# A change to a kernel

A Trainium2 kernel in Tile. Each change is traced through the code before it is run; then its result is given, and at the end why.

## The inputs

From the reference program:

~~~python
D_MODEL = 1024
BATCH = 1
SEQ = 1024
DEPTH = 1
MIX_WIDTH = D_MODEL
A_HEADS = 8
A_KV_HEADS = 2
A_GROUP = A_HEADS // A_KV_HEADS
B_HEADS = 8
HEAD_DIM = MIX_WIDTH // (A_HEADS + B_HEADS)
A_WIDTH = A_HEADS * HEAD_DIM
A_KV_WIDTH = A_KV_HEADS * HEAD_DIM
B_WIDTH = B_HEADS * HEAD_DIM
PROJ_WIDTH = A_WIDTH + 2 * A_KV_WIDTH + 3 * B_WIDTH
WINDOW = 128
BLOCK = 128
GRID_W = 64
NA_ROWS_MAX = 8
NA_COLS = 16
T5_BUCKETS = 32
T5_MAX_DIST = 128
PEER_HEADS = 8
PEER_N_KEYS = 128
PEER_N_EXPERTS = PEER_N_KEYS * PEER_N_KEYS
PEER_TOPK = 16
PEER_QDIM = 256
PEER_CHUNK = 128
ALPHA = (2 * DEPTH) ** 0.25
BETA = (8 * DEPTH) ** -0.25
LN_EPS = 1e-5
NEG = -1e30
kernel_name = 'hymba_window_natten_peer_deepnorm'
_first_inputs = setup_inputs
_narrow_inputs = setup_inputs
~~~

The reference program's inputs, by name, type and shape:

~~~text
x: float32 [1, 1024, 1024]
w_in: float32 [1, 1024, 2304]
w_o: float32 [1, 1024, 1024]
attn_sink: float32 [1, 8]
na_rpb: float32 [1, 8, 15, 31]
t5_table: float32 [32, 8]
gnorm_a: float32 [1, 512]
gnorm_b: float32 [1, 512]
ln1_g: float32 [1, 1024]
ln1_b: float32 [1, 1024]
ln2_g: float32 [1, 1024]
ln2_b: float32 [1, 1024]
peer_wq: float32 [1, 1024, 2048]
peer_keys: float32 [1, 8, 2, 128, 128]
peer_u: float32 [1, 16384, 1024]
peer_v: float32 [1, 16384, 1024]
~~~

## The kernel

This version passes the check below.

~~~python
import math
from contextlib import ExitStack
import numpy as np
import concourse.bass as bass
import concourse.tile as tile
from concourse import mybir
from concourse._compat import with_exitstack
from concourse.masks import make_identity
F32 = mybir.dt.float32
F32R = mybir.dt.float32r
BF16 = mybir.dt.bfloat16
I32 = mybir.dt.int32
U32 = mybir.dt.uint32
AF = mybir.ActivationFunctionType
OP = mybir.AluOpType
AX = mybir.AxisListType
PSUM = bass.MemoryType.PSUM
P = 128
S = 1024
D = 1024
KT = D // P
NT = S // P
NEG = -1e30
BIG = -3.0e38
ALPHA = 2.0 ** 0.25
EPS = 1e-5
NE = 16384
TOPK = 16
WIDTHS = [TOPK // (a + 1) for a in range(8)]
OFFS = [sum(WIDTHS[:a]) for a in range(8)]
NCAND = sum(WIDTHS) + 8
NB = 1
GBUF = 4
ND = 5
NG = NT - ND
DN = ND * P
GC = 32
NS = 3
ZP = 0.0
ZA = [2, 3, 3]
EG = 4
GACT = 4
SB = 2
KB = 5
WB = 3
PORD = [8, 0, 1, 2, 3, 13, 9, 4, 10, 5, 11, 6, 12, 7, 14, 15, 16, 17]
START = OFFS + list(range(NCAND - 8, NCAND))
def bcast_rows(ap, n):
    return bass.AP(tensor=ap.tensor, offset=ap.offset, ap=[[0, P], [1, n]])
@with_exitstack
def trunk(ctx, tc, x, xt, wqk, wo, gn, sink, biasa, biasb, ln, wq, keyst, uv, ut, vt, out):
    nc = tc.nc
    f = lambda ap: ap.bitcast(F32)
    const = ctx.enter_context(tc.tile_pool(name="const", bufs=1))
    ident = const.tile([P, P], F32, name="ident")
    make_identity(nc, ident)
    ones = const.tile([P, P], F32, name="ones")
    nc.vector.memset(ones, 1.0)
    eps = const.tile([P, 1], F32, name="eps")
    nc.vector.memset(eps, EPS)
    iota = const.tile([P, P], F32, name="iota")
    nc.gpsimd.iota(iota, pattern=[[1, P]], base=0, channel_multiplier=0,
                   allow_small_or_imprecise_dtypes=True)
    wrow = const.tile([P, TOPK - 1], F32, name="wrow")
    for a in range(1, TOPK):
        nc.vector.memset(wrow[:, a - 1:a], float(START[a] - START[a - 1]))
    sk = const.tile([P, 8], F32, name="sk")
    nc.scalar.dma_start(sk, bcast_rows(sink, 8))
    gnc = const.tile([P, KT], F32, name="gnc")
    nc.scalar.dma_start(gnc, gn)
    lnt = const.tile([P, 2, D], F32, name="lnt")
    def load_ln(g):
        for i in range(2):
            nc.scalar.dma_start(lnt[:, i, :], bcast_rows(ln[2 * g + i], D))
    def split(hi, lo, raw, lo_eng=None):
        cp = nc.scalar.copy(hi, raw)
        nc.vector.tensor_sub(lo, raw, f(hi))
        return cp
    def mm3(ps, wh, wl, mh, ml, first, last):
        nc.tensor.matmul(ps, wh, mh, start=first, stop=False)
        nc.tensor.matmul(ps, wh, ml, start=False, stop=False)
        nc.tensor.matmul(ps, wl, mh, start=False, stop=last)
    def layer_norm(dst, r, small, tmp):
        st = small.tile([P, 2, 6], F32, name="st")
        for j in range(2):
            nc.vector.bn_stats(st[:, j, :], r[:, j * 512:(j + 1) * 512])
        mv = small.tile([P, 2], F32, name="mv")
        nc.vector.bn_aggr(mv, st)
        rs = small.tile([P, 2], F32, name="rs")
        nc.scalar.activation(rs[:, 0:1], mv[:, 1:2], AF.Sqrt, bias=eps, scale=1.0)
        nc.vector.reciprocal(rs[:, 0:1], rs[:, 0:1])
        nc.vector.scalar_tensor_tensor(tmp, r, mv[:, 0:1], lnt[:, 0, :], op0=OP.subtract, op1=OP.mult)
        nc.vector.scalar_tensor_tensor(dst, tmp, rs[:, 0:1], lnt[:, 1, :], op0=OP.mult, op1=OP.add)
    qd = tc.dram_tile([16, 3, 64, S], F32, name="qd")
    kd = tc.dram_tile([10, 2, 64, S], F32, name="kd")
    xs = tc.dram_tile([NT, P, D], F32, name="xs")
    wqd = tc.dram_tile([16, 2, P, KT, P], F32, name="wqd")
    xd = tc.dram_tile([2, P, KT, DN], F32, name="xd")
    gs = tc.dram_tile([NS * P // GC * P * P * GC, 1], F32, name="gs")
    gd = tc.dram_tile([(ND - NS) * P // GC, P, P, GC], F32, name="gd")
    rt = ctx.enter_context(tc.tile_pool(name="route", bufs=1))
    eidx = {t: rt.tile([P, P], I32, name=f"eidx{t}") for t in range(ND, NT)}
    gate = {t: rt.tile([P, P], F32, name=f"gate{t}") for t in range(ND, NT)}
    def chunks(n):
        m = -(-n // 512)
        return [(j * n // m, n // m) for j in range(m)]
    def top16(vals, idx, src, pool, n):
        tmp = pool.tile([P, P], F32, name="t16")
        nc.vector.max(vals[:, 0:8], src)
        nc.vector.max_index(idx[:, 0:8], vals[:, 0:8], src)
        nc.vector.match_replace(tmp[:, :n], vals[:, 0:8], src, BIG)
        nc.vector.max(vals[:, 8:16], tmp[:, :n])
        nc.vector.max_index(idx[:, 8:16], vals[:, 8:16], tmp[:, :n])
    zero = const.tile([P, 256], F32, name="zero")
    nc.vector.memset(zero, 0.0)
    pc = const.tile([P, 2], I32, name="pc")
    nc.gpsimd.iota(pc, pattern=[[0, 2]], base=0, channel_multiplier=1)
    base = const.tile([P, NS + 1], F32, name="base")
    nc.vector.tensor_scalar(pc[:, 0:1], pc[:, 0:1], GC - 1, None, op0=OP.bitwise_and)
    nc.vector.tensor_scalar(pc[:, 1:2], pc[:, 1:2], P - GC, None, op0=OP.bitwise_and)
    nc.vector.tensor_copy(base[:, 0:1], pc[:, 0:1])
    nc.vector.tensor_copy(base[:, NS:], pc[:, 1:2])
    nc.vector.scalar_tensor_tensor(base[:, 0:1], base[:, NS:], float(P * P), base[:, 0:1], op0=OP.mult, op1=OP.add)
    for t in range(1, NS):
        nc.vector.tensor_scalar(base[:, t:t + 1], base[:, 0:1], float(t * P * P * P), None, op0=OP.add)
    cleared = []
    added = {}
    ZN = 8
    owed = [0.0]
    zt = P * P // (256 * ZN)
    gz = gs.rearrange("(z p n c) one -> z p n (c one)", z=NS * zt, p=P, c=256)
    SYNC = mybir.DependencyInfo(mybir.DependencyClass.Sync, mybir.DependencyReason.DATA)
    def clear(after, n):
        owed[0] += n
        while owed[0] >= 1 and len(cleared) < NS * zt:
            owed[0] -= 1
            st = nc.scalar.dma_start(gz[len(cleared)], zero[:, None, :].to_broadcast([P, ZN, 256]))
            tc.add_manual_dep(st.ins, after.ins.name, SYNC, reason="pace")
            cleared.append(st.ins)
    def scatter(t, h, idx, g):
        new = []
        for k in range(h * TOPK, (h + 1) * TOPK):
            st = nc.gpsimd.indirect_dma_start(
                out=gs, out_offset=bass.IndirectOffsetOnAxis(ap=idx[:, k:k + 1], axis=0),
                in_=g[:, k:k + 1], in_offset=None, compute_op=OP.add)
            before = added[t, h - 1] if h else cleared[t * zt:(t + 1) * zt]
            tc.declare_no_dep(st.ins, group="gates", keep=before, reason="other tokens, or other experts of a token")
            for b in before:
                tc.add_manual_dep(st.ins, b.name, SYNC, reason="gates of the head before")
            tc.add_to_no_dep_group("gates", st.ins)
            new.append(st.ins)
        added[t, h] = new
    def decode(idx, g, sv, iv, pool, t=None):
        s2 = sv.rearrange("p (h two) k -> p h two k", two=2)
        fi = pool.tile([P, 8, 2, TOPK], F32, name="fi", bufs=1)
        nc.vector.tensor_copy(fi, iv.rearrange("p (h two) k -> p h two k", two=2))
        cv = pool.tile([P, 8, NCAND], F32, name="cv", bufs=1)
        for a in range(8):
            w = WIDTHS[a]
            nc.vector.tensor_tensor(cv[:, :, OFFS[a]:OFFS[a] + w], s2[:, :, 1, 0:w],
                                    s2[:, :, 0, a:a + 1].to_broadcast([P, 8, w]), OP.add)
        nc.vector.tensor_tensor(cv[:, :, NCAND - 8:], s2[:, :, 0, 8:16],
                                s2[:, :, 1, 0:1].to_broadcast([P, 8, 8]), OP.add)
        fs = pool.tile([P, 8, TOPK], F32, name="fs", bufs=1)
        pos = pool.tile([P, 8, TOPK], U32, name="pos", bufs=1)
        for h in range(8):
            top16(fs[:, h, :], pos[:, h, :], cv[:, h, :], pool, NCAND)
        pf = pool.tile([P, 8, TOPK], F32, name="pf", bufs=1)
        nc.vector.tensor_copy(pf, pos)
        dlt = pool.tile([P, 8, TOPK - 1], F32, name="dlt", bufs=1)
        nc.vector.tensor_sub(dlt, fi[:, :, 0, 1:], fi[:, :, 0, 0:TOPK - 1])
        nc.vector.scalar_tensor_tensor(dlt, dlt, 64.0, wrow[:, None, :].to_broadcast([P, 8, TOPK - 1]),
                                       op0=OP.mult, op1=OP.add)
        big = pool.tile([P, 8, 8, TOPK], F32, name="big", bufs=1)
        ef = pool.tile([P, 8, TOPK], F32, name="ef", bufs=1)
        e2 = pool.tile([P, 8, TOPK], F32, name="e2", bufs=1)
        bsum = big.rearrange("p a h k -> p h k a")
        nc.vector.tensor_scalar(big[:, 0, :, :], fi[:, :, 0, 0:1].to_broadcast([P, 8, TOPK]), 64.0, None, op0=OP.mult)
        for a in range(1, TOPK):
            nc.vector.scalar_tensor_tensor(big[:, a % 8, :, :], pf, START[a] - 0.5,
                                           dlt[:, :, a - 1:a].to_broadcast([P, 8, TOPK]), op0=OP.is_ge, op1=OP.mult)
            if a % 8 == 7:
                nc.vector.tensor_reduce(ef if a == 7 else e2, bsum, AX.X, OP.add)
        nc.vector.tensor_add(ef, ef, e2)
        ei = pool.tile([P, 2, 8 * TOPK], I32, name="ei", bufs=1)
        e0 = ef.rearrange("p h k -> p (h k)")
        nc.vector.tensor_copy(ei[:, 0, :], e0)
        nc.vector.tensor_scalar(ei[:, 1, :], ei[:, 0, :], 63, None, op0=OP.bitwise_and)
        nc.vector.tensor_scalar(ei[:, 0, :], ei[:, 0, :], 6, 7, op0=OP.logical_shift_right, op1=OP.logical_shift_left)
        of = pool.tile([P, 2, 8, TOPK], F32, name="of", bufs=1)
        nc.vector.tensor_copy(of.rearrange("p a h k -> p a (h k)"), ei)
        nc.vector.tensor_sub(pf, pf, of[:, 1])
        for b in range(TOPK):
            nc.vector.scalar_tensor_tensor(big[:, b % 8, :, :], pf, float(b),
                                           fi[:, :, 1, b:b + 1].to_broadcast([P, 8, TOPK]),
                                           op0=OP.is_equal, op1=OP.mult)
            if b % 8 == 7:
                nc.vector.tensor_reduce(ef if b == 7 else e2, bsum, AX.X, OP.add)
        nc.vector.tensor_add(ef, ef, e2)
        if t is None:
            nc.vector.tensor_add(idx.rearrange("p (h k) -> p h k", h=8), ef, of[:, 0])
        else:
            nc.vector.tensor_scalar(ef, ef, float(P * GC), base[:, t:t + 1], op0=OP.mult, op1=OP.add)
            nc.vector.scalar_tensor_tensor(idx.rearrange("p (h k) -> p h k", h=8), of[:, 0], GC / P, ef,
                                           op0=OP.mult, op1=OP.add)
        gv = g.rearrange("p (h k) -> p h k", h=8)
        nc.vector.tensor_tensor(gv, fs, fs[:, :, 0:1].to_broadcast([P, 8, TOPK]), OP.subtract)
        nc.scalar.activation(g, g, AF.Exp)
        gs = pool.tile([P, 8], F32, name="gs")
        nc.vector.tensor_reduce(gs, gv, AX.X, OP.add)
        nc.vector.reciprocal(gs, gs)
        nc.vector.tensor_mul(gv, gv, gs[:, :, None].to_broadcast([P, 8, TOPK]))
    late = ExitStack()
    with ExitStack() as att:
        kvp = att.enter_context(tc.tile_pool(name="kvp", bufs=1))
        v = kvp.tile([P, NT, 640], F32, name="v")
        ac = att.enter_context(tc.tile_pool(name="ac", bufs=1))
        qp = att.enter_context(tc.tile_pool(name="qp", bufs=2))
        kp = att.enter_context(tc.tile_pool(name="kp", bufs=KB))
        wop = att.enter_context(tc.tile_pool(name="wop", bufs=2))
        sp = att.enter_context(tc.tile_pool(name="sp", bufs=6))
        bp = att.enter_context(tc.tile_pool(name="bp", bufs=4))
        tp = att.enter_context(tc.tile_pool(name="tp", bufs=5))
        yp = att.enter_context(tc.tile_pool(name="yp", bufs=1))
        xp1 = att.enter_context(tc.tile_pool(name="xp1", bufs=2))
        small = att.enter_context(tc.tile_pool(name="small", bufs=4))
        ps_s = att.enter_context(tc.tile_pool(name="ps_s", bufs=SB, space=PSUM))
        ps_t = att.enter_context(tc.tile_pool(name="ps_t", bufs=2, space=PSUM))
        ps_y = att.enter_context(tc.tile_pool(name="ps_y", bufs=1, space=PSUM))
        x1 = {}
        pj = ExitStack()
        xp = pj.enter_context(tc.tile_pool(name="xp", bufs=1))
        wp = pj.enter_context(tc.tile_pool(name="wp", bufs=2))
        pp = pj.enter_context(tc.tile_pool(name="pp", bufs=1, space=PSUM))
        def load_w(src):
            raw = wp.tile([P, KT, P], F32, name="wraw", bufs=WB)
            nc.sync.dma_start(raw, src)
            hi = wp.tile([P, KT, P], F32R, name="whi", bufs=WB)
            lo = wp.tile([P, KT, P], F32R, name="wlo", bufs=WB)
            split(hi, lo, raw)
            return hi, lo
        def project(half):
            o = half * 512
            ts = slice(4 * half, 4 * half + 4)
            xs_ = []
            first = load_w(wqk[PORD[0]])
            for k in range(KT):
                raw = wp.tile([P, 512], F32, name="xraw", bufs=3)
                (nc.scalar if half == 0 and k % 2 else nc.sync).dma_start(raw, xt[:, k, o:o + 512])
                xh = xp.tile([P, 512], F32R, name=f"xh{k}")
                xl = xp.tile([P, 512], F32R, name=f"xl{k}")
                split(xh, xl, raw)
                xs_.append((xh, xl))
            for n, c in enumerate(PORD):
                hi, lo = first if n == 0 else load_w(wqk[c])
                ps = pp.tile([P, 512], F32, name="pq", bufs=2)
                for k, (xh, xl) in enumerate(xs_):
                    mm3(ps, hi[:, k, :], lo[:, k, :], xh, xl, k == 0, k == KT - 1)
                if c < 13:
                    sh = wp.tile([P, 512], F32R, name="sh")
                    sl = wp.tile([P, 512], F32R, name="sl")
                    if c < 8:
                        sc = wp.tile([P, 512], F32, name="qo")
                        nc.scalar.activation(sc, ps, AF.Copy, scale=0.125)
                    else:
                        sc = ps
                    last = split(sh, sl, sc)
                    for i, m in ((0, sh), (2 if c < 8 else 1, sl)):
                        if c < 4:
                            g0 = 4 * (c // 2) + c % 2
                            dst = qd[g0:g0 + 3:2, i, :, o:o + 512]
                        elif c < 8:
                            dst = qd[2 * c:2 * c + 2, i, :, o:o + 512]
                        else:
                            dst = kd[2 * (c - 8):2 * (c - 8) + 2, i, :, o:o + 512]
                        nc.scalar.dma_start(dst, f(m))
                    if c < 8:
                        nc.scalar.dma_start(qd[g0:g0 + 3:2, 1, :, o:o + 512] if c < 4 else qd[2 * c:2 * c + 2, 1, :, o:o + 512], f(sh))
                else:
                    va = wp.tile([P, 512], F32, name="qo")
                    last = nc.scalar.copy(va, ps)
                    pt = pp.tile([P, 4, P], F32, name="pv")
                    for j in range(4):
                        nc.tensor.transpose(pt[:, j, :], va[:, j * P:(j + 1) * P], ident)
                    nc.vector.tensor_copy(v[:, ts, (c - 13) * P:(c - 12) * P], pt)
                if half == 1:
                    clear(last, ZP)
        def softmax(s, n, negm, den, h):
            return nc.scalar.activation(s[:, :n], s[:, :n], AF.Exp, bias=negm[:, h:h + 1], scale=1.0,
                                        accum_out=den[:, h:h + 1])
        def finish(y, yn, half, rd):
            rx = yp.tile([P, 4, 2, 64], F32, name="rx")
            nc.scalar.copy(rx, rd[:, :, :, None].to_broadcast([P, 4, 2, 64]))
            pt = ps_t.tile([P, 4, P], F32, name="pt")
            for i in range(4):
                nc.tensor.transpose(pt[:, i, :], rx[:, i].rearrange("p e d -> p (e d)"), ident)
            rb = yp.tile([P, 4, P], F32, name="rb")
            nc.scalar.copy(rb, pt)
            yv = yn[:, 4 * half:4 * half + 4, :]
            nc.vector.tensor_mul(yv, y, rb)
            nc.scalar.activation(rb, yv, AF.Square)
            ss = ps_t.tile([P, 4, P], F32, name="pt")
            for i in range(4):
                nc.tensor.matmul(ss[:, 0, :], ones, rb[:, i, :], start=(i == 0), stop=(i == 3))
            rr = yp.tile([P, P], F32, name="rr", bufs=2)
            nc.scalar.activation(rr, ss[:, 0, :], AF.Sqrt, bias=eps, scale=1.0 / 512.0)
            nc.vector.reciprocal(rr, rr)
            for i in range(4):
                nc.vector.scalar_tensor_tensor(yv[:, i, :], yv[:, i, :], gnc[:, 4 * half + i:4 * half + i + 1], rr,
                                               op0=OP.mult, op1=OP.mult)
        evac = [0]
        def attend(y, heads, ss, n, vrow, vcol, pairs):
            nch = (n + P - 1) // P
            pts = []
            for j in range(nch):
                w = min(P, n - j * P)
                pt = ps_t.tile([P, 4, P], F32, name="pt")
                for i, h in enumerate(heads):
                    nc.tensor.transpose(pt[:w, i, :], ss[h][:, j * P:j * P + w], ident)
                pT = tp.tile([P, 4, P], F32, name="pT")
                evac[0] += 1
                if evac[0] % 3:
                    nc.scalar.copy(pT[:w], pt[:w])
                else:
                    nc.vector.tensor_copy(pT[:w], pt[:w])
                pts.append((w, pT))
            for grp in pairs:
                for j, (w, pT) in enumerate(pts):
                    for part, c0, src, dst in grp:
                        nc.tensor.matmul(y[64 * part:64 * part + 64, dst], v[:w, vrow + j, c0:c0 + 64],
                                         pT[:w, src, :], start=(j == 0), stop=(j == nch - 1))
        def att_steps(t):
            tok = slice(t * P, (t + 1) * P)
            def load_q(grp):
                qq = qp.tile([P, 4, P], F32R, name="qq")
                ql = qp.tile([64, 4, P], F32R, name="ql")
                grp = qd[4 * grp:4 * grp + 4, :, :, tok].rearrange("h i p n -> (i p) h n")
                nc.sync.dma_start(f(qq), grp[0:P])
                nc.sync.dma_start(f(ql), grp[P:])
                return qq, ql
            def load_k(hd, k0, n):
                kk = kp.tile([P, 576], F32R, name="kk")
                nc.sync.dma_start(f(kk[:, :n]), kd[hd, :, :, k0:k0 + n].rearrange("i p n -> (i p) n"))
                return kk
            def scores(ps, q, i, kk, cols):
                qq, ql = q
                nc.tensor.matmul(ps, qq[:, i, :], kk[:, cols], start=True, stop=False)
                nc.tensor.matmul(ps, ql[:, i, :], kk[0:64, cols], start=False, stop=True)
            blocks = [m for m in (t - 1, t, t + 1) if 0 <= m < NT]
            n = P * len(blocks)
            k0 = blocks[0] * P
            c0 = 0 if t > 0 else P
            mx = small.tile([P, 8], F32, name="mx")
            den = small.tile([P, 8], F32, name="den")
            negm = small.tile([P, 8], F32, name="negm")
            es = small.tile([P, 8], F32, name="es")
            hv = lambda a: a.rearrange("p (g i) -> p g i", g=2)
            ka = [load_k(g, k0, n) for g in range(2)]
            for hb in range(2):
                ss = {}
                q = load_q(hb)
                for i in (2 * hb, 2 * hb + 1):
                    for g in range(2):
                        ps = ps_s.tile([P, 512], F32, name="ps")
                        scores(ps[:, :n], q, 2 * g + i - 2 * hb, ka[g], slice(0, n))
                        h = 4 * g + i
                        bt = bp.tile([P, 576], F32, name="bt")
                        nc.sync.dma_start(bt[:, :n], biasa[:, h, c0:c0 + n])
                        s = sp.tile([P, 576], F32, name="s")
                        ss[h] = s
                        nc.vector.tensor_tensor_reduce(s[:, :n], ps[:, :n], bt[:, :n], 1.0, sk[:, h:h + 1],
                                                       OP.add, OP.max, mx[:, h:h + 1])
                if hb == 0:
                    yield
                    yn = yp.tile([P, 8, P], F32, name="yn", bufs=2)
                    y = ps_y.tile([P, 4, P], F32, name="y")
                i0 = 2 * hb
                sl = lambda a: hv(a)[:, :, i0:i0 + 2]
                nc.vector.tensor_scalar_mul(sl(negm), sl(mx), -1.0)
                nc.vector.tensor_sub(sl(es), sl(sk), sl(mx))
                nc.scalar.activation(sl(es), sl(es), AF.Exp)
                heads = [i0, i0 + 1, 4 + i0, 5 + i0]
                for h in heads:
                    last = softmax(ss[h], n, negm, den, h)
                clear(last, ZA[t] if t < len(ZA) else 0)
                nc.vector.tensor_add(sl(den), sl(den), sl(es))
                nc.vector.reciprocal(sl(den), sl(den))
                attend(y, heads, ss, n, blocks[0], None,
                       [[(g, 64 * g, slice(2 * g, 2 * g + 2), slice(i0, i0 + 2)) for g in range(2)]])
            finish(y, yn, 0, den.rearrange("p (g i) -> p i g", g=2))
            if t < 2 or t > 5:
                n, hw, k0 = 512, 256, 0 if t < 2 else 512
            else:
                n, hw, k0 = 576, 288, (t - 2) * P
            mx = small.tile([P, 8], F32, name="mx")
            mx2 = small.tile([P, 8], F32, name="mx2")
            den = small.tile([P, 8], F32, name="den")
            negm = small.tile([P, 8], F32, name="negm")
            y = ps_y.tile([P, 4, P], F32, name="y")
            for hb in range(2):
                h0 = 4 * hb
                heads = list(range(h0, h0 + 4))
                ss = {}
                q = load_q(2 + hb)
                for i in (2 * hb, 2 * hb + 1):
                    for e in range(2):
                        h = 2 * i + e
                        kk = load_k(2 + h, k0, n)
                        bt = bp.tile([P, 576], F32, name="bt")
                        nc.sync.dma_start(bt, biasb[t, h])
                        s = sp.tile([P, 576], F32, name="s")
                        ss[h] = s
                        for j in range(2):
                            js = slice(j * hw, (j + 1) * hw)
                            ps = ps_s.tile([P, 512], F32, name="ps")
                            scores(ps[:, :hw], q, h - h0, kk, js)
                            nc.vector.tensor_tensor_reduce(s[:, js], ps[:, :hw], bt[:, js], 1.0,
                                                           mx2[:, h:h + 1] if j else BIG, OP.add, OP.max,
                                                           (mx if j else mx2)[:, h:h + 1])
                nc.vector.tensor_scalar_mul(negm[:, h0:h0 + 4], mx[:, h0:h0 + 4], -1.0)
                for h in heads:
                    last = softmax(ss[h], n, negm, den, h)
                clear(last, ZA[t] if t < len(ZA) else 0)
                nc.vector.reciprocal(den[:, h0:h0 + 4], den[:, h0:h0 + 4])
                attend(y, heads, ss, n, k0 // P, None,
                       [[(h % 2, P + 64 * h, h - h0, h // 2) for h in (h0 + 2 * i, h0 + 2 * i + 1)] for i in range(2)])
            finish(y, yn, 1, den.rearrange("p (i e) -> p i e", e=2))
            yns[t] = yn
        yns = {}
        def att_out(t0):
            tiles = (t0, t0 + 1)
            rs_ = []
            for t in tiles:
                r = xp1.tile([P, D], F32, name="x1")
                nc.sync.dma_start(r, x[t * P:(t + 1) * P, :])
                rs_.append(r)
            for j in range(2):
                js = slice(j * 512, (j + 1) * 512)
                pm = [ps_s.tile([P, 512], F32, name="ps") for _ in tiles]
                for k in range(0, KT, 2):
                    w = wop.tile([P, 2, 512], F32, name="wo")
                    nc.sync.dma_start(w, wo[:, k:k + 2, js])
                    for i in range(2):
                        for n, t in enumerate(tiles):
                            nc.tensor.matmul(pm[n], yns[t][:, k + i, :], w[:, i, :], start=(k + i == 0),
                                             stop=(k + i == KT - 1))
                for n, t in enumerate(tiles):
                    nc.vector.scalar_tensor_tensor(rs_[n][:, js], rs_[n][:, js], ALPHA, pm[n], op0=OP.mult, op1=OP.add)
            for n, t in enumerate(tiles):
                r = rs_[n]
                layer_norm(r, r, small, r)
                nc.sync.dma_start(xs[t], r)
                x1[t] = r
        steps = {}
        def att_head(t):
            steps[t] = att_steps(t)
            next(steps[t])
        def att_main(t):
            for _ in steps[t]:
                pass
        project(0)
        load_ln(0)
        att_head(0)
        att_main(0)
        att_head(1)
        att_main(1)
        att_out(0)
        project(1)
        pj.close()
        rs = late.enter_context(tc.tile_pool(name="rs", bufs=2, side="right"))
        r1 = att.enter_context(tc.tile_pool(name="r1", bufs=1))
        rw = att.enter_context(tc.tile_pool(name="rw", bufs=2))
        rb = att.enter_context(tc.tile_pool(name="rb", bufs=2))
        ps_q = att.enter_context(tc.tile_pool(name="ps_q", bufs=1, space=PSUM))
        ps_r = att.enter_context(tc.tile_pool(name="ps_r", bufs=4 - SB, space=PSUM))
        def route(pr):
            tiles = (2 * pr, 2 * pr + 1)
            th = r1.tile([P, KT, 2 * P], F32R, name="th")
            tl = r1.tile([P, KT, 2 * P], F32R, name="tl")
            for n, t in enumerate(tiles):
                tok = slice(n * P, (n + 1) * P)
                for q in range(2):
                    pt = ps_q.tile([P, 4, P], F32, name="pq")
                    for j in range(4):
                        k = 4 * q + j
                        nc.tensor.transpose(pt[:, j, :], x1[t][:, k * P:(k + 1) * P], ident)
                    nc.scalar.copy(th[:, 4 * q:4 * q + 4, tok], pt)
                    nc.vector.tensor_sub(tl[:, 4 * q:4 * q + 4, tok], pt, f(th[:, 4 * q:4 * q + 4, tok]))
                if t < ND:
                    nc.scalar.dma_start(xd[0, :, :, t * P:(t + 1) * P], f(th[:, :, tok]))
                    nc.scalar.dma_start(xd[1, :, :, t * P:(t + 1) * P], f(tl[:, :, tok]))
            stop_ = {t: rs.tile([P, 16, TOPK], F32, name="stop", bufs=4) for t in tiles}
            itop = {t: rs.tile([P, 16, TOPK], U32, name="itop", bufs=4) for t in tiles}
            for c in range(16):
                if pr == 0 and c % 4 == 0:
                    raw = r1.tile([P, P, GC], F32, name="stage").rearrange("p a c -> p (a c)")
                    raw = raw.rearrange("p (n k c) -> p n k c", n=4, k=KT)
                    nc.sync.dma_start(raw, wq[c:c + 4].rearrange("n p k c -> p n (k c)"))
                kt = rw.tile([P, P], F32, name="kt")
                nc.sync.dma_start(kt, keyst[:, c, :])
                hi = rw.tile([P, KT, P], F32R, name="qhi")
                lo = rw.tile([P, KT, P], F32R, name="qlo")
                if pr == 0:
                    split(hi, lo, raw[:, c % 4])
                    nc.gpsimd.dma_start(wqd[c, 0], f(hi))
                    nc.gpsimd.dma_start(wqd[c, 1], f(lo))
                else:
                    nc.sync.dma_start(f(hi), wqd[c, 0])
                    nc.sync.dma_start(f(lo), wqd[c, 1])
                ps = ps_q.tile([P, 4, P], F32, name="pq").rearrange("p a b -> p (a b)")[:, :2 * P]
                for k in range(KT):
                    nc.tensor.matmul(ps, hi[:, k, :], th[:, k, :], start=(k == 0), stop=False)
                    nc.tensor.matmul(ps, hi[:, k, :], tl[:, k, :], start=False, stop=False)
                    nc.tensor.matmul(ps, lo[:, k, :], th[:, k, :], start=False, stop=(k == KT - 1))
                q = rw.tile([P, 2 * P], F32, name="q")
                nc.scalar.copy(q, ps)
                pc = ps_q.tile([P, 4, P], F32, name="pq")
                for n in range(2):
                    nc.tensor.matmul(pc[:, n, :], q[:, n * P:(n + 1) * P], kt, start=True, stop=True)
                sc = rw.tile([P, 2, P], F32, name="sc")
                nc.scalar.copy(sc, pc[:, 0:2, :])
                for n, t in enumerate(tiles):
                    top16(stop_[t][:, c, :], itop[t][:, c, :], sc[:, n, :], rs, P)
            dense = []
            for t in tiles:
                if t >= ND:
                    decode(eidx[t], gate[t], stop_[t], itop[t], rs)
                    continue
                idx = rs.tile([P, P], I32, name="idxd", bufs=4)
                g = rs.tile([P, P], F32, name="gated", bufs=4)
                decode(idx, g, stop_[t], itop[t], rs, t if t < NS else None)
                (dense if t < NS else todo).append((t, idx, g))
            for h in range(8):
                for t, idx, g in dense:
                    scatter(t, h, idx, g)
        todo = []
        def build(n):
            for t, idx, g in todo[:n]:
                ij = rb.tile([P, 2, P], F32, name="ij", bufs=1)
                tmp = rb.tile([P, 2, P], I32, name="ijt", bufs=1)
                nc.vector.tensor_scalar(tmp[:, 0, :], idx, 7, None, op0=OP.logical_shift_right)
                nc.vector.tensor_scalar(tmp[:, 1, :], idx, 127, None, op0=OP.bitwise_and)
                nc.vector.tensor_copy(ij, tmp)
                pt = ps_r.tile([P, 4, P], F32, name="pr")
                nc.tensor.transpose(pt[:, 0, :], ij[:, 0, :], ident)
                nc.tensor.transpose(pt[:, 1, :], ij[:, 1, :], ident)
                nc.tensor.transpose(pt[:, 2, :], g, ident)
                tt = rb.tile([P, 3, P], F32, name="tt", bufs=1)
                nc.scalar.copy(tt, pt[:, 0:3, :])
                for q in range(P // GC):
                    stage = r1.tile([P, P, GC], F32, name="stage")
                    for s in range(GC // 4):
                        ps = ps_r.tile([P, 4, P], F32, name="pr")
                        pi = rb.tile([P, 4, P], F32, name="pi")
                        tok0 = q * GC + s * 4
                        io4 = iota[:, None, :].to_broadcast([P, 4, P])
                        nc.vector.tensor_tensor(pi, io4, tt[:, 0, tok0:tok0 + 4, None].to_broadcast([P, 4, P]),
                                                OP.is_equal)
                        qj = rb.tile([P, 4, P], F32, name="qj")
                        if s % 4 < GACT:
                            nc.vector.tensor_tensor(qj, io4, tt[:, 1, tok0:tok0 + 4, None].to_broadcast([P, 4, P]),
                                                    OP.is_equal)
                        for c in range(4):
                            tok = tok0 + c
                            if s % 4 < GACT:
                                nc.scalar.activation(qj[:, c, :], qj[:, c, :], AF.Copy, scale=tt[:, 2, tok:tok + 1])
                            else:
                                nc.vector.tensor_scalar(qj[:, c, :], iota, tt[:, 1, tok:tok + 1],
                                                        tt[:, 2, tok:tok + 1], op0=OP.is_equal, op1=OP.mult)
                            nc.tensor.matmul(ps[:, c, :], qj[:, c, :], pi[:, c, :], start=True, stop=True)
                        nc.scalar.copy(stage[:, :, 4 * s:4 * s + 4].rearrange("p i c -> p c i"), ps)
                    nc.sync.dma_start(gd[(t - NS) * (P // GC) + q], stage)
            del todo[:n]
        att_head(2)
        route(0)
        att_main(2)
        att_head(3)
        att_main(3)
        att_head(4)
        att_out(2)
        att_main(4)
        route(1)
        att_head(5)
        att_main(5)
        build(1)
        att_head(6)
        att_out(4)
        att_main(6)
        route(2)
        att_head(7)
        att_main(7)
        build(1)
        att_out(6)
        route(3)
        build(9)
    late.close()
    dx = ctx.enter_context(tc.tile_pool(name="dx", bufs=1))
    dh = dx.tile([P, KT, DN], F32R, name="dh")
    dl = dx.tile([P, KT, DN], F32R, name="dl")
    nc.sync.dma_start(f(dh), xd[0])
    nc.sync.dma_start(f(dl), xd[1])
    x1p = ctx.enter_context(tc.tile_pool(name="x1p", bufs=2, side="right"))
    x1 = {}
    load_ln(1)
    gp = ctx.enter_context(tc.tile_pool(name="gp", bufs=GBUF, side="right"))
    ga = ctx.enter_context(tc.tile_pool(name="ga", bufs=1, side="right"))
    sm = ctx.enter_context(tc.tile_pool(name="sm", bufs=2))
    def residual_ln(t, r, tmp):
        layer_norm(tmp, r, sm, r)
        nc.sync.dma_start(out[t * P:(t + 1) * P, :], tmp)
    def gather_gen():
        for t in range(ND, NT):
            acc = ga.tile([P, D], F32, name="acc")
            x1[t] = x1p.tile([P, D], F32, name="xg")
            nc.scalar.dma_start(x1[t], xs[t])
            hh = ga.tile([P, P], F32, name="hh", bufs=2)
            for b in range(P // NB):
                tiles = []
                for k in range(b * NB, (b + 1) * NB):
                    u = gp.tile([P, 2 * D], F32, name="uv")
                    nc.gpsimd.indirect_dma_start(out=u, out_offset=None, in_=uv,
                                                 in_offset=bass.IndirectOffsetOnAxis(ap=eidx[t][:, k:k + 1], axis=0))
                    nc.vector.scalar_tensor_tensor(u[:, 0:D], u[:, 0:D], 1.0, x1[t], op0=OP.mult, op1=OP.mult,
                                                   accum_out=hh[:, k:k + 1])
                    tiles.append((k, u))
                sl = slice(b * NB, (b + 1) * NB)
                nc.scalar.activation(hh[:, sl], hh[:, sl], AF.Gelu)
                nc.vector.tensor_mul(hh[:, sl], hh[:, sl], gate[t][:, sl])
                for k, u in tiles:
                    if k == 0:
                        nc.vector.tensor_scalar_mul(acc, u[:, D:], hh[:, 0:1])
                    else:
                        nc.vector.scalar_tensor_tensor(acc, u[:, D:], hh[:, k:k + 1], acc, op0=OP.mult, op1=OP.add)
                if b == P // NB - 1:
                    nc.vector.scalar_tensor_tensor(acc, x1[t], ALPHA, acc, op0=OP.mult, op1=OP.add)
                    residual_ln(t, acc, x1[t])
                yield
    gen = gather_gen()
    total = NG * P // NB
    done = [0]
    def pump(n):
        while n > 0 and done[0] < total:
            next(gen)
            done[0] += 1
            n -= 1
    dn = ctx.enter_context(tc.tile_pool(name="dn", bufs=2))
    ph = ctx.enter_context(tc.tile_pool(name="ph", bufs=1, space=PSUM))
    RES = 3
    po = [ph.tile([P, 2, 512], F32, name=f"po{c}") for c in range(RES)]
    facc = [dx.tile([P, 2, 512], F32, name=f"facc{c}") for c in range(RES, ND)]
    hch = chunks(DN)
    gt = {}
    prev = []
    gv = gs.rearrange("(q j i c) one -> q j i (c one)", j=P, i=P, c=GC)
    def load_g(g):
        gt[g] = dn.tile([P, DN // GC, EG, GC], F32, name="gt")
        sl = slice(g * EG, (g + 1) * EG)
        ns = NS * P // GC
        ld = nc.sync.dma_start(gt[g][:, 0:ns], gv[:, :, sl, :].rearrange("q j i c -> j q i c"))
        for t in range(NS):
            for b in added[t, 7]:
                tc.add_manual_dep(ld.ins, b.name, SYNC, reason="gates of every head")
        if NS < ND:
            nc.sync.dma_start(gt[g][:, ns:], gd[:, :, sl, :].rearrange("q j i c -> j q i c"))
    def hstage(e, pend):
        raw = dn.tile([P, KT, P], F32, name="raw", bufs=3)
        nc.sync.dma_start(raw, ut[e])
        uh = dn.tile([P, KT, P], F32R, name="uh")
        ul = dn.tile([P, KT, P], F32R, name="ul")
        split(uh, ul, raw)
        gl = dn.tile([P, DN], F32, name="gl")
        for j, (o, n) in enumerate(hch):
            ps = ph.tile([P, 512], F32, name="h")
            for k in range(KT):
                mm3(ps[:, :n], uh[:, k, :], ul[:, k, :], dh[:, k, o:o + n], dl[:, k, o:o + n], k == 0, k == KT - 1)
            nc.scalar.activation(gl[:, o:o + n], ps[:, :n], AF.Gelu)
            if j == 0 and pend is not None:
                vres(*pend)
        glv = gl.rearrange("p (q c) -> p q c", c=GC)
        nc.vector.tensor_mul(glv, glv, gt[e // EG][:, :, e % EG, :])
        ah = dn.tile([P, DN], F32R, name="ah", bufs=3)
        al = dn.tile([P, DN], F32R, name="al", bufs=3)
        split(ah, al, gl)
        raw = dn.tile([P, D], F32, name="raw", bufs=3)
        nc.sync.dma_start(raw, vt[e * P:(e + 1) * P, :])
        vh = dn.tile([P, D], F32R, name="vh", bufs=3)
        vl = dn.tile([P, D], F32R, name="vl", bufs=3)
        split(vh, vl, raw)
        return ah, al, vh, vl
    def vmm(ps, c, j, a, first, last):
        ah, al, vh, vl = a
        cs, js = slice(c * P, (c + 1) * P), slice(j * 512, (j + 1) * 512)
        nc.tensor.matmul(ps, ah[:, cs], vh[:, js], start=first, stop=False)
        nc.tensor.matmul(ps, ah[:, cs], vl[:, js], start=False, stop=False)
        nc.tensor.matmul(ps, al[:, cs], vh[:, js], start=False, stop=last)
    ne = NE // P
    def vres(e, a):
        for c in range(RES):
            for j in range(2):
                vmm(po[c][:, j, :], c, j, a, e == 0, e == ne - 1)
    def vflush(e, a):
        prev.append(a)
        if len(prev) == 2:
            for c in range(RES, ND):
                acc = facc[c - RES]
                for j in range(2):
                    ps = ph.tile([P, 512], F32, name="fl")
                    for n, b in enumerate(prev):
                        vmm(ps, c, j, b, n == 0, n == 1)
                    if e == 1:
                        nc.scalar.copy(acc[:, j, :], ps)
                    else:
                        fl = dn.tile([P, 512], F32, name="fl", bufs=2)
                        nc.scalar.copy(fl, ps)
                        nc.vector.tensor_add(acc[:, j, :], acc[:, j, :], fl)
            prev.clear()
    fed = 0
    pend = None
    load_g(0)
    for e in range(ne):
        if e % EG == 0 and e + EG < ne:
            load_g(e // EG + 1)
        a = hstage(e, pend)
        if pend is not None:
            vflush(*pend)
        pend = (e, a)
        while fed < min(total, total * (e + 4) // ne):
            pump(1)
            fed += 1
    vres(*pend)
    vflush(*pend)
    pump(total)
    for c in range(ND):
        r = dn.tile([P, D], F32, name="raw", bufs=3)
        nc.scalar.dma_start(r, xs[c])
        src = (po[c] if c < RES else facc[c - RES]).rearrange("p j c -> p (j c)")
        nc.vector.scalar_tensor_tensor(r, r, ALPHA, src, op0=OP.mult, op1=OP.add)
        residual_ln(c, r, r)
def _bias_tables(t5_table, na_rpb):
    q = np.arange(P)[:, None]
    rel = np.arange(3 * P)[None, :] - P - q
    n = np.abs(rel)
    edges = np.array([1, 2, 3, 4, 5, 6, 7, 8, 12, 16, 23, 32, 46, 64, 91])
    bucket = np.searchsorted(edges, n, side="right") + np.where(rel > 0, 16, 0)
    ok = n <= P
    a = np.where(ok[None], t5_table.T[:, bucket], np.float32(NEG)).astype(np.float32)
    a = np.ascontiguousarray(a.transpose(1, 0, 2))
    b = np.full((NT, 8, P, 576), NEG, np.float32)
    qc = np.arange(64)[:, None]
    kc = np.arange(64)[None, :]
    cs = np.clip(qc - 8, 0, 48)
    cm = (kc >= cs) & (kc < cs + 16)
    dc = np.clip(kc - qc, -15, 15) + 15
    for t in range(NT):
        base = 0 if t < 2 else (8 if t > 5 else 2 * t - 4)
        for e in range(2):
            r = 2 * t + e
            s0 = min(max(r - 4, 0), 8)
            for kr in range(s0, s0 + 8):
                o = (kr - base) * 64
                b[t, :, e * 64:e * 64 + 64, o:o + 64] = np.where(cm[None], na_rpb[:, kr - r + 7, :][:, dc],
                                                                np.float32(NEG))
    return a, b
def kernel(**inputs):
    import concourse.bacc as _bacc
    import concourse.tile as _tile
    from concourse import mybir as _mybir
    from concourse.bass_utils import run_bass_kernel_spmd as _run
    i = {k: np.asarray(v) for k, v in inputs.items()}
    x = i["x"][0]
    w = i["w_in"][0]
    o1, o2, o3, o4, o5 = 512, 640, 768, 1280, 1792
    cols = [np.concatenate([np.arange(64 * j, 64 * j + 64), np.arange(64 * (4 + j), 64 * (4 + j) + 64)])
            for j in range(4)]
    cols += [np.arange(o3 + P * j, o3 + P * (j + 1)) for j in range(4)]
    cols += [np.arange(o1, o2)]
    cols += [np.arange(o4 + P * j, o4 + P * (j + 1)) for j in range(4)]
    cols += [np.arange(o2, o3)]
    cols += [np.arange(o5 + P * j, o5 + P * (j + 1)) for j in range(4)]
    pack = lambda m: m.reshape(KT, P, m.shape[1]).transpose(1, 0, 2)
    wqk = np.stack([pack(w[:, c]) for c in cols])
    rows = np.concatenate(cols[:4] + [np.arange(512, 1024)])
    gn = np.concatenate([i["gnorm_a"][0], i["gnorm_b"][0]])[rows].reshape(KT, P).T
    ba, bb = _bias_tables(i["t5_table"], i["na_rpb"][0])
    wq = i["peer_wq"][0]
    arrs = dict(
        x=x, xt=pack(x.T), wqk=wqk, wo=pack(i["w_o"][0][rows]), gn=gn, sink=i["attn_sink"],
        biasa=ba, biasb=bb, ln=np.concatenate([i["ln1_g"], i["ln1_b"], i["ln2_g"], i["ln2_b"]]),
        wq=np.stack([pack(wq[:, P * c:P * (c + 1)]) for c in range(16)]),
        keyst=i["peer_keys"][0].reshape(16, P, P).transpose(2, 0, 1),
        uv=np.concatenate([i["peer_u"][0], i["peer_v"][0]], axis=1),
        ut=i["peer_u"][0].reshape(P, P, KT, P).transpose(0, 3, 2, 1), vt=i["peer_v"][0])
    nc = _bacc.Bacc("TRN2", target_bir_lowering=False, num_devices=1)
    arrays, args = {}, []
    for name, a in arrs.items():
        a = np.ascontiguousarray(a)
        arrays[f"in_{name}_dram"] = a
        args.append(nc.dram_tensor(f"in_{name}_dram", a.shape, _mybir.dt.from_np(a.dtype), kind="ExternalInput").ap())
    args.append(nc.dram_tensor("out_0_dram", (S, D), F32, kind="ExternalOutput").ap())
    with _tile.TileContext(nc, schedule_with_timeline_sim=True) as tc:
        trunk(tc, *args)
    r = _run(nc, [arrays], core_ids=[0])
    return r.results[0]["out_0_dram"].reshape(1, S, D)
~~~

## The check

Each version is built for the chip and then run in the instruction-level simulator with its race detector on. The run must end, and the outputs must be finite and agree with the reference within bounds. A version can fail by a data race, a semaphore race, a deadlock, NaN or inf, wrong values, a read of memory that it has not written, or a refusal by the build. The simulator fills memory that was never written with NaN and refuses most reads of bytes that still belong to an earlier tile. Tile gives a tile its slot at its first write; tiles of one tag take their slots in the order in which the code first writes them, while other ready work may be reordered; a deadlock over slots is found when the kernel is built.

## Change 1, to the kernel above

~~~diff
--- before.py
+++ after.py
@@ -36,14 +36,13 @@
 DN = ND * P
 GC = 32
 NS = 3
-ZP = 0.0
-ZA = [2, 3, 3]
+ZA = [3, 3, 2]
 EG = 4
 GACT = 4
 SB = 2
-KB = 5
-WB = 3
-PORD = [8, 0, 1, 2, 3, 13, 9, 4, 10, 5, 11, 6, 12, 7, 14, 15, 16, 17]
+KB = 4
+PORD = [8, 0, 1, 13, 2, 3, 9, 4, 10, 5, 14, 15, 11, 6, 12, 7, 16, 17]
+SHB = 1
 START = OFFS + list(range(NCAND - 8, NCAND))
 def bcast_rows(ap, n):
     return bass.AP(tensor=ap.tensor, offset=ap.offset, ap=[[0, P], [1, n]])
@@ -232,59 +231,58 @@
         xp = pj.enter_context(tc.tile_pool(name="xp", bufs=1))
         wp = pj.enter_context(tc.tile_pool(name="wp", bufs=2))
         pp = pj.enter_context(tc.tile_pool(name="pp", bufs=1, space=PSUM))
-        def load_w(src):
-            raw = wp.tile([P, KT, P], F32, name="wraw", bufs=WB)
-            nc.sync.dma_start(raw, src)
-            hi = wp.tile([P, KT, P], F32R, name="whi", bufs=WB)
-            lo = wp.tile([P, KT, P], F32R, name="wlo", bufs=WB)
+        def load_w(c):
+            raw = wp.tile([P, KT, P], F32, name="wraw")
+            nc.sync.dma_start(raw, wqk[c])
+            hi = wp.tile([P, KT, P], F32R, name="whi")
+            lo = wp.tile([P, KT, P], F32R, name="wlo")
             split(hi, lo, raw)
             return hi, lo
-        def project(half):
-            o = half * 512
-            ts = slice(4 * half, 4 * half + 4)
-            xs_ = []
-            first = load_w(wqk[PORD[0]])
-            for k in range(KT):
-                raw = wp.tile([P, 512], F32, name="xraw", bufs=3)
-                (nc.scalar if half == 0 and k % 2 else nc.sync).dma_start(raw, xt[:, k, o:o + 512])
-                xh = xp.tile([P, 512], F32R, name=f"xh{k}")
-                xl = xp.tile([P, 512], F32R, name=f"xl{k}")
-                split(xh, xl, raw)
-                xs_.append((xh, xl))
-            for n, c in enumerate(PORD):
-                hi, lo = first if n == 0 else load_w(wqk[c])
-                ps = pp.tile([P, 512], F32, name="pq", bufs=2)
-                for k, (xh, xl) in enumerate(xs_):
-                    mm3(ps, hi[:, k, :], lo[:, k, :], xh, xl, k == 0, k == KT - 1)
-                if c < 13:
-                    sh = wp.tile([P, 512], F32R, name="sh")
-                    sl = wp.tile([P, 512], F32R, name="sl")
-                    if c < 8:
-                        sc = wp.tile([P, 512], F32, name="qo")
-                        nc.scalar.activation(sc, ps, AF.Copy, scale=0.125)
+        xh = xp.tile([P, KT, S], F32R, name="xh")
+        xl = xp.tile([P, KT, S], F32R, name="xl")
+        ws = {}
+        def load_x(half):
+            ts = slice(half * 512, half * 512 + 512)
+            for k in range(0, KT, 2):
+                raw = wp.tile([P, 2, 512], F32, name="wraw")
+                (nc.scalar if half == 0 and k % 4 else nc.sync).dma_start(raw, xt[:, k:k + 2, ts])
+                split(xh[:, k:k + 2, ts], xl[:, k:k + 2, ts], raw)
+        def project(n0, n1):
+            for n in range(n0, n1):
+                c = PORD[n]
+                if n == 0:
+                    ws[c] = load_w(c)
+                    load_x(0)
+                hi, lo = ws.pop(c) if c in ws else load_w(c)
+                for half in range(2):
+                    if n == 0 and half == 1:
+                        load_x(1)
+                    ts = slice(half * 512, half * 512 + 512)
+                    ps = pp.tile([P, 512], F32, name="pq", bufs=2)
+                    for k in range(KT):
+                        mm3(ps, hi[:, k, :], lo[:, k, :], xh[:, k, ts], xl[:, k, ts], k == 0, k == KT - 1)
+                    if c < 13:
+                        sh = wp.tile([P, 512], F32R, name="sh", bufs=SHB)
+                        sl = wp.tile([P, 512], F32R, name="sl", bufs=SHB)
+                        if c < 8:
+                            nc.scalar.activation(sh, ps, AF.Copy, scale=0.125)
+                            nc.vector.scalar_tensor_tensor(sl, ps, 0.125, f(sh), op0=OP.mult, op1=OP.subtract)
+                            g0 = 4 * (c // 2) + c % 2
+                            heads = slice(g0, g0 + 3, 2) if c < 4 else slice(2 * c, 2 * c + 2)
+                            for i, m in ((0, sh), (2, sl), (1, sh)):
+                                nc.scalar.dma_start(qd[heads, i, :, ts], f(m))
+                        else:
+                            split(sh, sl, ps)
+                            heads = slice(2 * (c - 8), 2 * (c - 8) + 2)
+                            for i, m in ((0, sh), (1, sl)):
+                                nc.scalar.dma_start(kd[heads, i, :, ts], f(m))
                     else:
-                        sc = ps
-                    last = split(sh, sl, sc)
-                    for i, m in ((0, sh), (2 if c < 8 else 1, sl)):
-                        if c < 4:
-                            g0 = 4 * (c // 2) + c % 2
-                            dst = qd[g0:g0 + 3:2, i, :, o:o + 512]
-                        elif c < 8:
-                            dst = qd[2 * c:2 * c + 2, i, :, o:o + 512]
-                        else:
-                            dst = kd[2 * (c - 8):2 * (c - 8) + 2, i, :, o:o + 512]
-                        nc.scalar.dma_start(dst, f(m))
-                    if c < 8:
-                        nc.scalar.dma_start(qd[g0:g0 + 3:2, 1, :, o:o + 512] if c < 4 else qd[2 * c:2 * c + 2, 1, :, o:o + 512], f(sh))
-                else:
-                    va = wp.tile([P, 512], F32, name="qo")
-                    last = nc.scalar.copy(va, ps)
-                    pt = pp.tile([P, 4, P], F32, name="pv")
-                    for j in range(4):
-                        nc.tensor.transpose(pt[:, j, :], va[:, j * P:(j + 1) * P], ident)
-                    nc.vector.tensor_copy(v[:, ts, (c - 13) * P:(c - 12) * P], pt)
-                if half == 1:
-                    clear(last, ZP)
+                        va = wp.tile([P, 512], F32, name="sh", bufs=SHB)
+                        nc.scalar.copy(va, ps)
+                        pt = pp.tile([P, 4, P], F32, name="pv")
+                        for j in range(4):
+                            nc.tensor.transpose(pt[:, j, :], va[:, j * P:(j + 1) * P], ident)
+                        nc.vector.tensor_copy(v[:, 4 * half:4 * half + 4, (c - 13) * P:(c - 12) * P], pt)
         def softmax(s, n, negm, den, h):
             return nc.scalar.activation(s[:, :n], s[:, :n], AF.Exp, bias=negm[:, h:h + 1], scale=1.0,
                                         accum_out=den[:, h:h + 1])
@@ -458,14 +456,15 @@
         def att_main(t):
             for _ in steps[t]:
                 pass
-        project(0)
+        project(0,6)
         load_ln(0)
         att_head(0)
+        project(6,12)
         att_main(0)
+        project(12,18)
         att_head(1)
         att_main(1)
         att_out(0)
-        project(1)
         pj.close()
         rs = late.enter_context(tc.tile_pool(name="rs", bufs=2, side="right"))
         r1 = att.enter_context(tc.tile_pool(name="r1", bufs=1))
@@ -579,15 +578,15 @@
         att_head(4)
         att_out(2)
         att_main(4)
+        att_head(5)
         route(1)
-        att_head(5)
         att_main(5)
         build(1)
         att_head(6)
         att_out(4)
         att_main(6)
+        att_head(7)
         route(2)
-        att_head(7)
         att_main(7)
         build(1)
         att_out(6)
~~~

### Trace

1. The hunks, in order.
 - Constants: `ZP` is gone, `ZA = [3, 3, 2]`, `KB` goes from 5 to 4, `WB` is gone, `PORD` is permuted, `SHB = 1` is new.
 - `load_w(c)`: `wraw`, `whi` and `wlo` fall back to the pool's 2 buffers.
 - `xh` and `xl` become two `[P, KT, S]` tiles in `xp`. `load_x` stages through tag `wraw`.
 - `project(n0, n1)`: takes a range of `PORD` and does both halves. `sh` and `sl` have one buffer, `qo` is gone, `va` shares tag `sh`. The query low part becomes a `scalar_tensor_tensor` reading PSUM. The calls `clear(last, ZP)` are gone.
 - Call order: `project(0,6)`, head 0, `project(6,12)`, main 0, `project(12,18)`, head 1, main 1, `att_out(0)`.
 - `att_head(5)` moves before `route(1)`, and `att_head(7)` before `route(2)`.

2. Clearing. `zt = 16384 // 2048 = 8`, so `NS * zt = 24` clears are needed. `clear(last, ZA[t] ...)` runs twice in part A and twice in part B of each t. That gives 12 after t=0 and 24 after t=1. `route(0)` scatters t=0 and 1 with `cleared[0:8]` and `cleared[8:16]`; `route(1)` uses `cleared[16:24]`. All exist by then. The old loop variable `last` is no longer needed in `project`. Closed.

3. SBUF space in the projection phase, bytes per partition.
 - Changed pools: `xp` is 2 × 8 × 1024 × 4 = 65536. `wp` is 3 tags × 2 × 4096 = 24576, plus `sh` and `sl` at 4096. Together 94208, against 32768 + 36864 + 6144 + 12288 = 88064 before. `KB` gives back 2304, so the growth is 3840.
 - The rest, with small tiles rounded to 32 bytes: const 10976, route 3072, v 20480, qp 8192, kp 9216, wop 8192, sp 13824, bp 9216, tp 10240, yp 13312, xp1 8192, small 1152. Sum 116064.
 - Total 116064 + 94208 = 210272. The Trainium skill's SBUF page leaves about 208 KiB, 212992 bytes, after the descriptor scratch. About 2.7 KB remain. It fits.

4. PSUM banks: ps_s 2, ps_t 2, ps_y 1, `pq` 2, `pv` 1. Eight in all, as many as exist.

5. Slots. At n=0, `ws[8]` takes one `wraw`, one `whi`, one `wlo`; the `wraw` is released after its split. `load_x(0)` makes four `[P, 2, 512]` tiles of 4096 bytes that rotate through 2 slots, each freed by its own split. `load_x(1)` runs before half 1 and does not wait for `hi` and `lo`. With `SHB = 1`, `sh` of half 1 waits for the three stores of half 0, and those depend on nothing later. No cycle.

6. Operands. `nc.vector.scalar_tensor_tensor(sl, ps, 0.125, f(sh), ...)` has one PSUM input and one SBUF input; the VectorE limit is one PSUM tensor. It computes ps × 0.125 − sh, the same low part as before. All tiles start at partition 0. Legal. `qd[heads, i, :, ts]` is [2, 64, 512] against [128, 512], the same pairing as before.

7. Who writes the data each attention step reads? `project(0,6)` covers `PORD[0:6]` = 8, 0, 1, 13, 2, 3.
 - c=8 writes `kd[0:2]`. c=0 gives g0=0, heads 0 and 2; c=1 gives heads 1 and 3; c=2 gives 4 and 6; c=3 gives 5 and 7. So `qd[0:8]` is written. c=13 writes `v` columns 0 to 127.
 - `att_head(0)` runs `att_steps(0)` to its `yield`, which sits under `if hb == 0`. It reads `kd[0]`, `kd[1]` and `qd[0:4]`. All written.

8. `project(6,12)` covers `PORD[6:12]` = 9, 4, 10, 5, 14, 15.
 - c=9 writes `kd[2:4]`, c=10 writes `kd[4:6]`, c=4 writes `qd[8:10]`, c=5 writes `qd[10:12]`.
 - c=14 writes v columns 128 to 255 and c=15 writes 256 to 383.

9. `att_main(0)` is `for _ in steps[t]: pass`. Does it stop half-way through part B, before the last projections? The generator contains one `yield` only, already consumed by `att_head(0)`, so the loop runs it to the end.
 - Part A, hb=1: `load_q(1)` reads `qd[4:8]`, and v columns 0 to 127 are used. Written.
 - Part B, hb=0: `load_q(2)` reads `qd[8:12]`. h = 0..3 read `kd[2..5]`. `attend` uses `P + 64 * h` = 128 to 383. Written.
 - Part B, hb=1: `load_q(2 + hb)` is `load_q(3)` and reads `qd[12:16, :, :, 0:128]`. h = 4..7 call `load_k(2 + h, ...)`, reading `kd[6..9]`. `attend` reads v columns 384 to 639.

10. Does anything earlier write those? `qd[12:14]` comes from c=6 and `qd[14:16]` from c=7. `kd[6:8]` comes from c=11 and `kd[8:10]` from c=12. The v columns come from c=16 and c=17. `PORD[12:18]` = 11, 6, 12, 7, 16, 17, which is exactly `project(12,18)`, and that call stands after `att_main(0)`. `ws` holds nothing ahead of time: only c=8 is stored there. No other line writes `qd`, `kd` or `v`.

11. Could scheduling save it? Tile derives dependencies from the traced order. The reads precede the writes in the trace, so `project(12,18)`'s stores become write-after-read successors of these loads, not predecessors. The loads from `qd[12:16]` and `kd[6..9]` take DRAM bytes never written, on every schedule. The same ordering rules out a race: the later writes are held behind the reads.

12. Remaining moves. `att_head(5)` before `route(1)` holds 4 of 6 `s` slots and 2 of 4 `kk` slots. `route(1)` uses neither tag, and its `x1[2]` and `x1[3]` stay until `att_out(4)`, which still follows. `att_head(7)` before `route(2)` has the same shape, with `att_out(6)` afterwards. Part B loads `kk` after `ka` is last used by hb=1 in part A, so `KB = 4` is enough. No cycle.

13. Weighing. Space, banks, slots, clearing and operands close. The certain fault is in the second half of part B for tile 0, which reads queries, keys and values that the next projection call would produce. The unwritten bytes are NaN in the simulator, so NaN on the way is the rival description. The first event is the load from never-written `qd` and `kd`, so the forecast is a read of unwritten memory.

Verdict before the run: it reads memory that it has not written, or goes out of bounds (chance of passing: 3 in 100).

### Result

The version produced NaN or inf.

~~~text
NonfiniteError: qd_92 has 65536 nan elements, 100%
~~~

## Trying a fix

Steps 9 and 10 found this. The 65536 elements of qd_92 match 128 × 4 × 128, the qq load of load_q(3) in att_main(0). All of them are NaN because project(12,18) writes qd[12:16] afterwards; its kd and v parts are late as well.

~~~diff
--- before.py
+++ after.py
@@ -461,6 +461,6 @@
         att_head(0)
         project(6,12)
+        project(12,18)
         att_main(0)
-        project(12,18)
         att_head(1)
         att_main(1)
~~~

All 18 chunks are now traced before the rest of tile 0, so qd[12:16], kd[6:10] and v columns 384 to 639 are written first. Head 0 and project(6,12) keep their new places. Pools and the 24 clears stay unchanged. During the last projection head 0 still holds 4 of 6 s slots, which project never requests. A later fault hidden by the NaN is the remaining risk, and a small one. Chance of passing: 92 in 100.

The patched version passed the check.

The run confirms that the traced order was the fault; the patched version was not run on a chip. The patch cures it, since tile 0 now reads written queries, keys and values. It gives up placing the rest of tile 0 between `project(6,12)` and `project(12,18)`. A second `yield` before part B, with `project(12,18)` at that point, would, by the code, keep part A there (not run). No run tested the moves of `att_head(5)` and `att_head(7)` alone.

## Why change 1 failed

The deciding rule is how Tile derives dependencies: they follow the traced order, so a store traced after a load cannot feed it. In the kernel before the change, `project(0)` ran all 18 column blocks for tokens 0 to 511 first, which covered tile 0.

A chip would be harmed too: by the code, the last four heads of part B in tile 0 would take stale DRAM bytes as queries and keys, and whatever the SBUF tile `v` held in columns 384 to 639 as values (not run).

The trace in hindsight. The fault was found, but the kind of failure was not: a read of unwritten memory was forecast, and the check reported NaN. Steps 9 and 10 decided it, by following the generator past its only `yield` to `load_q(3)` and finding c=6 and c=7 in `PORD[12:18]`.

Step 13 is false in its conclusion, "so the forecast is a read of unwritten memory": the unwritten DRAM was reported as nonfinite data in `qd_92`, the outcome it had set aside as the rival.

Step 5 is loose in "`sh` of half 1 waits for the three stores of half 0": for a query block `sh` has two stores (i = 0 and 1) and `sl` has the third, and for a key block each has one; its conclusion of no cycle does not depend on this. The space total of 210272 and the eight banks recount correctly. The patched version passed with the slots, pools and banks as the change left them, so the conclusions of steps 3 to 5 and 12 hold there; they were not tested one by one.

To carry over. When producer calls are split and interleaved with a generator's consumers, follow each resume to its next `yield` and list every head, key and column it loads against the producers traced so far. An unwritten DRAM tile in this simulator can show up as NaN data.
